# A change to a kernel

A Trainium2 kernel in raw Bass. Each change is traced through the code before it is run; then its result is given, and at the end why.

## The inputs

From the reference program:

~~~python
D_MODEL = 1024
BATCH = 1
SEQ = 512
DEPTH = 2
HEAD_DIM = 64
FOX_HEADS = 8
NSA_HEADS = 8
NSA_KV_HEADS = 2
NSA_GROUP = NSA_HEADS // NSA_KV_HEADS
CMP_BLOCK = 32
CMP_STRIDE = 16
CMP_HIDDEN = 4 * HEAD_DIM
SEL_BLOCK = 64
SEL_TOPK = 16
WINDOW = 512
Q_BLOCK = 128
ROPE_THETA = 500000.0
ROPE_DIM = HEAD_DIM // 4
D_FF = 4 * D_MODEL
RMS_EPS = 1e-6
FORGET_BIAS_INIT = 3.0
FORCE_SCORE = 1e6
NEG_BIG = -1e30
FOX_W = FOX_HEADS * HEAD_DIM
NSA_W = NSA_HEADS * HEAD_DIM
KV_W = NSA_KV_HEADS * HEAD_DIM
SPLITS = (FOX_W, FOX_W, FOX_W, FOX_HEADS, NSA_W, 6 * KV_W, 3 * NSA_HEADS, D_MODEL, D_MODEL)
D_IN = sum(SPLITS)
GRID_W = 64
ROPE_THETA_2 = 10000.0
EPS = 1e-6
PLE_DIM = 256
MLA_HEADS = 8
MLA_Q_LORA = 256
MLA_KV_LORA = 128
MLA_NOPE = 64
MLA_ROPE = 32
MLA_V = 64
GLA_HEADS = 4
GLA_DK = 64
GLA_DV = 128
GLA_GATE_RANK = 16
GLA_GATE_NORM = 16.0
GLA_CHUNK = 64
GQA_HEADS = 16
GQA_KV_HEADS = 4
GQA_HEAD_DIM = 64
N_EXPERTS = 16
EC_CAPACITY_FACTOR = 2
EXPERT_FF = 1024
def setup_inputs(seed=0):
    out = dict(first_inputs(seed))
    for name, value in second_inputs(seed + 1).items():
        if name != "x":
            out[name + "_2"] = value
    return out
def setup_inputs(seed=0):
    import zlib
    import numpy as np
    out = dict(_drawn_inputs(seed))
    spreads = {}
    factors = {'norm_mix': 5.205,
     'b_forget': 3.276,
     'cmp_pos': 8.0,
     'cmp_b1': 8.0,
     'cmp_b2': 6.051,
     'norm_mlp': 3.282,
     'mla_q_norm_2': 8.0,
     'mla_kv_norm_2': 8.0,
     'gla_gate_b_fwd_2': 8.0,
     'gla_gate_w_bwd_2': 3.178,
     'gla_gate_b_bwd_2': 8.0,
     'gla_norm_2': 8.0,
     'gqa_q_norm_2': 8.0,
     'gqa_k_norm_2': 8.0,
     'ple_gate_b_2': 8.0}
    for name, (base, spread) in spreads.items():
        noise = np.random.default_rng([zlib.crc32(name.encode()), seed]).standard_normal(out[name].shape)
        drawn = base * np.exp(spread * noise) if base else spread * noise
        out[name] = __import__('jax').numpy.asarray(drawn.astype(out[name].dtype))
    for name, factor in factors.items():
        out[name] = (out[name] * factor).astype(out[name].dtype)
    return out
~~~

## The kernel

This version passes the check below. Parts that the changes do not touch are left out, as marked.

~~~python
from contextlib import ExitStack, contextmanager
import itertools
import numpy as np
import concourse.bass as bass
from concourse import mybir
F32 = mybir.dt.float32
F32R = mybir.dt.float32r
U32 = mybir.dt.uint32
ALU = mybir.AluOpType
ACT = mybir.ActivationFunctionType
AX = mybir.AxisListType
P = 128
T = 512
TT = T // P
D = 1024
DC = D // P
BANK = 512
NB = 8
RING = 4
SLOT = 2048
# ... lines 21 to 25 left out
LEAD = -1
H1 = 8
LO = 32
COL_QA, COL_KA, COL_VA, COL_F, COL_QB = 0, 512, 1024, 1536, 1544
# ... lines 30 to 36 left out
NE = 16
CAP = 2 * T // NE
PLE = 256
GC = 64
# ... lines 41 to 67 left out
SEMS = Names(banks=[], now=0, used=[])
MOST_NAMES = 48
@contextmanager
def stage(nc, label, names, clear=()):
    bank = SEMS.banks[SEMS.now]
# ... lines 73 to 81 left out
    SEMS["used"] = list(sems.values()) + list(clear)
class Pair:
    def __init__(self, hi, lo):
        self.hi, self.lo = hi, lo
    def __getitem__(self, key):
        return Pair(self.hi[key], self.lo[key])
def pair(nc, ctx, name, shape):
    return Pair(*(ctx.enter_context(sbuf(nc, f"{name}_{part}", shape, F32R)) for part in ("hi", "lo")))
def allot(nc, ctx, empty, name, shape):
    made = pair(nc, ctx, name, shape)
    empty.hi, empty.lo = made.hi, made.lo
def products(stationary, moving):
    return [(stationary.hi, moving.hi), (stationary.hi, moving.lo), (stationary.lo, moving.hi)]
class Ring:
    def __init__(self, nc, ctx):
        self.slots = ctx.enter_context(sbuf(nc, "w_ring", [P, RING, SLOT], F32))
        self.sets = [[ctx.enter_context(nc.semaphore(f"w_ready{a}{s}")) for s in range(RING)] for a in range(2)]
        self.now = 0
    def slot(self, t, kc, n=None):
        return self.slots[:, t % RING, 0:kc * n if n else SLOT].rearrange("p (k n) -> p k n", k=kc)
    def prefetch(self, eng, tiles, n=RING):
# ... lines 103 to 105 left out
def W(dram, kc, c0, n, row0=0):
    return dram[row0:row0 + kc * P, c0:c0 + n].rearrange("(k p) n -> p k n", p=P)
def out(rows, cols, mm, a=None, v=None, behind=0, run=None, bank=None, first=True, final=True, needs=None):
    return Names(rows=rows, cols=cols, mm=mm, a=a, v=v, behind=behind, run=run, bank=bank, first=first, final=final, needs=needs)
def tile(kc, n, load, outs, fence=False, raw=False):
    return Names(kc=kc, n=n, load=load, outs=outs, fence=fence, raw=raw)
def flips(C, src, dst, n=DC, halves=False, flipped=0):
    return Names(C=C, src=src, dst=dst, n=n, rms=None, halves=halves, flipped=flipped)
def norm_rows_of(ring):
    return ring.slots[:, 2:4, :].rearrange("p a (b n) -> p (a b) n", n=D)
def rms_flips(C, gain, h, ring):
    rows = norm_rows_of(ring)
    return Names(C=C, src=lambda i, j: rows[:, i, j * P:(j + 1) * P], dst=h, n=DC,
                 halves=False, rms=Names(gain=gain), flipped=0)
# ... lines 120 to 126 stand in the diff
    ring.now ^= n_w > 0
# ... lines 128 to 137 stand in the diff
            return whole[whole.index(n) - SPLITS] if whole.index(n) >= SPLITS else None
        def part(t, n):
            return lambda x: x[:, 0:t.kc * t.n].rearrange("p (k n) -> p k n", k=t.kc)
        outs_of = [t.outs(ring.slot(n, t.kc, t.n) if t.raw else Pair(part(t, n)(homes[home(n)].hi), part(t, n)(homes[home(n)].lo)) if t.kc else None)
                   for n, t in enumerate(tiles)]
        outs = [o for os in outs_of for o in os]
# ... lines 144 to 151 stand in the diff
        assert not (begun and lead)
        parts = 0 if begun else min(4, first)
        cuts = [first] if begun else [first * q // parts for q in range(parts + 1)]
        def splits(n):
            return parts + n
        goals = [whole[min(sum(k <= n for k in whole), len(whole) - 1)] if whole else -1 for n in range(n_w)]
# ... lines 158 to 160 left out
        bank = [k % banks if o.bank is None else o.bank for k, o in enumerate(outs)]
        before = [max((j for j in range(k) if bank[j] == bank[k] and (outs[j].a or outs[j].v)), default=None) for k in range(len(outs))]
        names = "out_done hi_done split evac_a evac_v chain_a chain_v also flipped lead_hi lead_done carried_hi carried"
        with stage(nc, label, f"{names} {side.names}" if side else names, clear=ready) as (block, s):
            s.update(done_a=done_a, done_v=done_v)
            @block.sync
            def _(sp):
# ... lines 168 to 174 stand in the diff
                    if rms and n == 2 and pre == 2:
                        sp.wait_ge(s.flipped, DC)
                    if n >= RING:
                        if splits(n - RING):
                            sp.wait_ge(s.split, splits(n - RING))
                        if tiles[n - RING].raw:
                            sp.wait_ge(s.out_done, last[n - RING])
                    for dst, src in t.load(ring.slot(n, t.kc, t.n)):
                        sp.dma_start(dst, src).then_inc(ready[n % RING], 16)
                    if side and n in side.sp_after:
                        side.sp_after[n](sp, s)
# ... lines 186 to 192 stand in the diff
                        sp.dma_start(dst, src).then_inc(ring.sets[ring.now][j], 16)
                if side and side.sp_late:
                    side.sp_late(sp, s)
                if also:
                    sp.wait_ge(s.also, 16 * len(also))
            @block.tensor
            def _(pe):
# ... lines 200 to 205 left out
                for n, t in enumerate(tiles):
# ... lines 207 to 211 left out
                    for o in outs_of[n]:
# ... lines 213 to 223 left out
                        if o.behind:
                            if outs[k - o.behind].v:
                                pe.wait_ge(s.evac_v, done_v[k - o.behind])
                            if outs[k - o.behind].a:
                                pe.wait_ge(s.evac_a, done_a[k - o.behind])
                        if lead and k == 1:
                            pe.wait_ge(s.lead_done, first if lead.halves else lead.n)
                        if lead and lead.halves and k == last[0]:
                            pe.wait_ge(s.lead_done, lead.n)
                        if o.run:
                            mm = o.run(pe)
                        for j, (lhsT, rhs) in enumerate(o.mm):
                            if k == 0 and n_w and j % 3 == 0 and j // 3 in cuts[:-1]:
                                pe.wait_ge(s.split, cuts.index(j // 3) + 1)
                            if lead and k == 0 and j % 3 == 0 and j // 3 < lead.n:
                                pe.wait_ge(s.lead_done, j // 3 + 1)
                            mm = pe.matmul(ps[0:o.rows, bank[k], 0:o.cols], lhsT, rhs, start=(o.first and j == 0), stop=(o.final and j == len(o.mm) - 1))
                        mm.then_inc(s.out_done, 1)
                        k += 1
            @block.scalar
            def _(act):
                chain = Chain(act, s.chain_a)
# ... lines 246 to 252 stand in the diff
                            act.activation(homes[0].hi[:, c], ring.slots[:, 0, c], ACT.Copy).then_inc(s.hi_done, 1)
                            if lead:
                                flipped_hi(cuts[q], cuts[q + 1])
                        return
                    if tiles[n].raw:
                        m = n - sum(k < n for k in whole)
                        act.activation(marks.hi[:, m:m + 1], ring.slots[:, n % RING, 0:1], ACT.Copy).then_inc(s.hi_done, 1)
                        return
# ... lines 261 to 267 stand in the diff
                        act.activation(lead.dst.hi[:, j, :], ps[:, j, :], ACT.Copy, scale=rms.gain[:, j:j + 1] if rms else 1.0).then_inc(s.lead_hi, 1)
                if carry:
                    carry.hi(act).then_inc(s.carried_hi, 1)
                split(0)
                if lead:
                    flipped_hi(first if n_w and parts > 1 else 0, lead.n)
                for n in range(len(tiles)):
                    for m in ahead_of(n):
                        split(m)
                    for k in range(last[n] - len(outs_of[n]), last[n]):
# ... lines 278 to 280 left out
                        if o.a:
                            act.wait_ge(s.out_done, k + 1)
                            o.a(act, ps[0:o.rows, bank[k], 0:o.cols], Names(chain=chain, s=s, k=k, done_a=done_a, done_v=done_v)).then_inc(s.evac_a, 1)
                if side and len(outs) in side.act:
                    side.act[len(outs)](act, s)
            @block.vector
# ... lines 287 to 293 stand in the diff
                            c = slice(cuts[q] * tiles[0].n, cuts[q + 1] * tiles[0].n)
                            dve.wait_ge(s.hi_done, q + 1)
                            dve.tensor_tensor(homes[0].lo[:, c], ring.slots[:, 0, c], homes[0].hi[:, c].bitcast(F32), ALU.subtract).then_inc(s.split, 1)
                            if lead:
                                flipped_lo(cuts[q], cuts[q + 1])
                        return
                    dve.wait_ge(s.hi_done, splits(n))
                    if tiles[n].raw:
                        m = n - sum(k < n for k in whole)
                        dve.tensor_tensor(marks.lo[:, m:m + 1], ring.slots[:, n % RING, 0:1], marks.hi[:, m:m + 1].bitcast(F32), ALU.subtract).then_inc(s.split, 1)
# ... lines 304 to 310 stand in the diff
                        dve.scalar_tensor_tensor(lead.dst.lo[:, j, :], ps[:, j, :], rms.gain[:, j:j + 1] if rms else 1.0,
                                                 lead.dst.hi[:, j, :].bitcast(F32), ALU.mult, ALU.subtract).then_inc(s.lead_done, 1)
                if carry:
                    dve.wait_ge(s.carried_hi, 1)
                    carry.lo(dve).then_inc(s.carried, 1)
# ... lines 316 to 320 left out
                for n in range(len(tiles)):
                    for m in ahead_of(n):
                        split(m)
                    for k in range(last[n] - len(outs_of[n]), last[n]):
# ... lines 325 to 327 left out
                        if o.v:
                            if o.a:
                                dve.wait_ge(s.evac_a, done_a[k])
                            else:
                                dve.wait_ge(s.out_done, k + 1)
                            o.v(dve, ps[0:o.rows, bank[k], 0:o.cols], Names(chain=chain, s=s, k=k, done_a=done_a, done_v=done_v)).then_inc(s.evac_v, 1)
                if side and len(outs) in side.dve:
                    side.dve[len(outs)](dve, s)
# ... lines 336 to 342 stand in the diff
    return out(P, cols, [m for j, k in enumerate(ks) for m in products(acts[:, k, i * P:(i + 1) * P], w[:, j, c0:c0 + cols])], **evac)
# ... lines 344 to 384 left out
S_BANK, T_BANK, O_BANK = 0, 4, 6
LAG = 3
C_SCORES, C_FLIP = 2, LAG + TT - 1
def attention(nc, label, ps, C, groups, kind, oT, ring, nxt, cmp=None, scratch=None, mask=None, begin=None):
# ... lines 389 to 416 left out
    with ExitStack() as ctx:
        def sb(name, shape):
            return ctx.enter_context(sbuf(nc, f"{label}_{name}", shape, F32))
# ... lines 420 to 433 left out
        with stage(nc, label, names) as (block, s):
# ... lines 435 to 438 left out
            def landed(eng, u, parts=None):
# ... lines 440 to 447 left out
            def _(pe):
                def scores(u):
# ... lines 450 to 453 left out
                    banks = [ps[:, S_BANK + 2 * (u % 2) + a, :] for a in range(2)]
# ... lines 455 to 532 left out
            def _(act):
                def exponentials(u):
# ... lines 535 to 580 left out
            def _(pool):
                for u in range(nu):
# ... lines 583 to 590 left out
                    for a in range(1 if u == FINAL else 2):
                        p = probs[:, u % (LAG + 1), a, 0:n]
                        gate = groups[g].gate(a, i) if groups[g].gate else C.ones[:, 0:1]
# ... lines 594 to 596 left out
            def _(dve):
# ... lines 598 to 614 left out
                def inverses(u):
# ... lines 616 to 620 left out
                    if u == FINAL:
                        dve.wait_ge(s.inverse, u + 1)
                        p = probs[:, u % (LAG + 1), 1, 0:keys(i)]
                        gate = groups[g].gate(1, i) if groups[g].gate else C.ones[:, 0:1]
# ... lines 625 to 683 left out
    if begin:
        c, b = groups[-1].chunk, bank_of(len(groups) - 1)
        return Names(hi=lambda act: act.activation(oT.hi[:, c, :], ps[:, b, :], ACT.Copy),
                     lo=lambda dve: dve.tensor_tensor(oT.lo[:, c, :], ps[:, b, :], oT.hi[:, c, :].bitcast(F32), ALU.subtract))
# ... lines 688 to 694 left out
def block1_layer(nc, ps, ring, C, x, I, l, pre, nxt):
    with ExitStack() as ctx:
        def sb(name, shape, c=ctx):
            return c.enter_context(sbuf(nc, name, shape, F32))
# ... lines 699 to 703 left out
        with ExitStack() as c2:
# ... lines 705 to 713 left out
            def columns(c0, dst, scale=1.0, j0=0):
                return tile(DC, 256, lambda slot: [(slot, W(w_in, DC, c0, 256))],
                            lambda w: [fm(w, h, 128 * j, P, range(DC), **to(dst[:, j0 + j, :], "AV"[j], scale)) for j in range(2)])
# ... lines 717 to 769 left out
                carry = attention(nc, "at", ps, C, groups, "causal", h, ring, y_tiles, cmp, kvc, later, begin=y_begun)
# ... lines 771 to 778 left out
QUARTERS, HOMES, IN_TURN = 4, 3, 11
# ... lines 780 to 787 left out
    def sb(name, shape):
        return ctx.enter_context(sbuf(nc, name, shape, F32))
# ... lines 790 to 797 left out
    ready = ring.sets[ring.now]
# ... lines 799 to 813 left out
    def splits(m, n):
        return number(m, n) + 4
    def home(m, n, k, cols):
        at = number(m, n) % HOMES
        return w[:, at, k * cols:k * cols + cols]
# ... lines 819 to 823 left out
        at = slice(i * P, i * P + P)
# ... lines 825 to 1193 left out
    def first(j):
        return dict(v=lambda e, p, st: e.tensor_tensor(sga[:, j, :], p, sga[:, j, :], ALU.mult))
# ... lines 1196 to 1204 left out
    tiles = [tile(4, 512, lambda slot, name=name, c=c: [(slot, W(I[name][l], 4, 512 * c, 512))],
                  lambda w, m=m, c=c, evac=evac: [out(P, T, [q for k in range(4) for q in products(w[:, k, j * P:(j + 1) * P], oT_of[0][:, 4 * m + k, :])],
                                                      **evac(4 * c + j)) for j in range(4)])
             for c in range(2) for m, (name, evac) in enumerate((("w_o_fox", first), ("w_o_nsa", second)))]
    return tiles, mixed_of, oT_of
def residual_tiles(w, actT, chunks, add, row0=0, needs=None, pairwise=False):
    held, quarters = [], chunks // 4
    def piece(w, c, i, q, **more):
        return out(P, 512, [m for j in range(4) for m in products(actT[:, 4 * q + j, i * P:(i + 1) * P], w[:, j, :])],
                   bank=4 * c + i, first=(q == 0), needs=needs(q) if needs and c == 0 and i == 0 else None, **more)
# ... lines 1215 to 1281 left out
def layer_norm_beside(nc, ctx, C, x, gain_dram, bias_dram, label):
    FRONT, BACK = 4, 10
    rows = ctx.enter_context(sbuf(nc, f"{label}_rows", [P, 2, D], F32))
    stats = ctx.enter_context(sbuf(nc, f"{label}_stats", [P, TT, 2, 6], F32))
    st = ctx.enter_context(sbuf(nc, f"{label}_st", [P, TT, 4], F32))
    def sp(sp, s):
        for n, dram in enumerate((gain_dram, bias_dram)):
            sp.dma_start(rows[:, n, :], dram.rearrange("(a n) -> a n", a=1).broadcast_to([P, D])).then_inc(s.l_rows, 16)
    def stat(dve, s, c, i):
        dve.wait_ge(s.evac_v, s.done_v[(FRONT if c == 0 else BACK) + i])
        dve.bn_stats(stats[:, i, c, :], x[:, i, 512 * c:512 * c + 512]).then_inc(s.l_stats, 1)
    def front(i):
        return lambda dve, s: stat(dve, s, 0, i)
    def moments(dve, s, i):
        stat(dve, s, 1, i)
        dve.wait_ge(s.l_stats, TT + i + 1)
        dve.bn_aggr(st[:, i, 0:2], stats[:, i, :, :].rearrange("p c n -> p (c n)")).then_inc(s.l_moments, 1)
    def finish(dve, s, i):
        d = x[:, i, :]
        dve.wait_ge(s.l_moments, i + 1)
        dve.wait_ge(s.l_rows, 32)
        dve.scalar_tensor_tensor(d, d, st[:, i, 0:1], rows[:, 0, :], ALU.subtract, ALU.mult).then_inc(s.l_less, 1)
        dve.wait_ge(s.l_std, i + 1)
        dve.reciprocal(st[:, i, 3:4], st[:, i, 2:3]).then_inc(s.l_less, 1)
        dve.wait_ge(s.l_less, 2 * i + 2)
        dve.scalar_tensor_tensor(d, d, st[:, i, 3:4], rows[:, 1, :], ALU.mult, ALU.add).then_inc(s.l_done, 1)
    def row(i, both=True):
        def go(dve, s):
            moments(dve, s, i)
            finish(dve, s, i)
        return go
    def deviation(i):
        def go(act, s):
            act.wait_ge(s.l_moments, i + 1)
            act.activation(st[:, i, 2:3], st[:, i, 1:2], ACT.Sqrt, bias=C.eps[:, :]).then_inc(s.l_std, 1)
        return go
    return beside("l_rows l_stats l_moments l_std l_less l_done", sp, {}, {BACK + i + 1: deviation(i) for i in range(TT)},
                  {**{FRONT + i + 1: front(i) for i in range(TT)}, **{BACK + i + 1: row(i) for i in range(TT)}}, nothing)
def compress_tables(nc, ctx, I, l, b1):
    def sb(name, shape):
        return ctx.enter_context(sbuf(nc, name, shape, F32))
# ... lines 1323 to 1366 left out
    loads = small_loads + [(cosc, I["c_cosc"]), (sinc, I["c_sinc"]), (perm, I["c_perm1"])]
# ... lines 1368 to 1403 left out
    def pool(pool, s):
        pool.memset(tmp, 0.0).then_inc(s.r_zeroed, 1)
        pool.memset(ones, 1.0).then_inc(s.zeroed, 1)
        pool.memset(h_tm, 0.0).then_inc(s.zeroed, 1)
        pool.memset(negc[:, :].bitcast(F32), 0.0).then_inc(s.zeroed, 1)
        pool.memset(kcmp, 0.0).then_inc(s.zeroed, 1)
        pool.memset(vcmp, 0.0).then_inc(s.zeroed, 1)
        pool.wait_ge(s.r_tables, 32)
        for p in range(pairs):
            pool.wait_ge(s[f"r_swap{p}"], 16 * 8)
            for c in (2 * p, 2 * p + 1):
                x = chunks[c][0]
                pool.tensor_tensor(x, x, cos, ALU.mult).then_inc(s.r_cosined, 1)
# ... lines 1417 to 1479 left out
        first = g[:, 0, 0:24].rearrange("p (h b) -> p h b", b=3)[:, :, 0]
# ... lines 1481 to 1503 left out
    side = beside(names, sp, {8: flip_gates, OUT_CMP: blocks_ready, OUT_GA + 1: flip_hidden, OUT_GA + 2: second_layer, OUT_GA + 4: swap_compressed},
                  {11: forget, 13: open_gates, OUT_CMP_END: gelu_ready, OUT_GA: rotations_done, OUT_GA + 3: keep_keys, OUT_GB + 4: forget_done},
                  {6: rotate(0), 7: rotate(1), 9: make_blocks, 11: rotate(2), 13: rotate(3), 15: sum_logs, OUT_GA + 1: keep_hidden, OUT_GA + 3: keep_values, OUT_GA + 7: rotate_keys},
                  pool, {3: load_small, 6: swap_pair(0), 7: swap_pair(1), 8: swap_pair(2), 9: swap_pair(3)})
    side.update(kcmp=kcmp, vcmp=vcmp, h_tm=h_tm, blk=blk, b1=b1)
    return side
def sums_norm(nc, label, ps, C, jobs, add, back, ring=None, nxt=()):
# ... lines 1511 to 1553 left out
    def sb(name, shape, dt=F32):
        return ctx.enter_context(sbuf(nc, name, shape, dt))
# ... lines 1556 to 1559 left out
    la, cum, spare = sb("la", [P, 4, T]), sb("cum", [P, 4, T]), og
# ... lines 1561 to 1567 left out
    landed = 16 * len(tables)
# ... lines 1569 to 1598 left out
    def gate(act, s, c, d):
        act.wait_ge(s.e_z, at(c, d) + 1)
        act.activation(la[:, at(c, d), :], ps[:, SUM_BANK + (at(c, d) + 1) % 4, :], ACT.Identity, bias=gb[:, d, c:c + 1]).then_inc(s.e_gate, 1)
# ... lines 1602 to 1730 left out
    def pool(pool, s):
        for n in range(LAST - RING + 1, LAST + 1):
            pool.wait_ge(s.split, n_split(n))
            pool.memset(ring.slots[:, n % RING, :], 0.0)
    names = ("n_gain n_x e_tables e_ones e_squared e_summed e_std e_inverse e_split e_spread e_scaled e_hi e_lo e_z e_gate e_log e_chain e_left "
             "e_dec e_exped e_mixed e_flipped e_kept")
    side = beside(names, sp,
                  {5: sums_and_gates, 7: last_gate, 8: spread, 21: flip(0, 1), 23: flip(2, 3)},
                  {3: square_queries, 4: square_keys, 6: roots_and_gates, 7: sigmoids, 10: round_chunks, 15: exponentials(0, 1), 17: exponentials(2, 3),
                   22: keep_a(0), 24: keep_a(2)},
                  {2: final_norm(0), 3: final_norm(1), 4: final_norm(2), 5: final_norm(3), 7: inverses, 9: scale, 10: logs, 11: scans,
                   13: totals, 14: then(rest_of_chunks, left_over), 16: mix(0), 17: mix(1), 19: mix(2), 20: mix(3),
                   22: keep_v(1), 24: keep_v(3)},
                  pool, {3: load_tables})
    side.update(qg=qg, kg=kg, kut=cum[:, :, :].rearrange("p (c d) t -> p c d t", c=2), dec=dec)
# ... lines 1746 to 1749 left out
        def sb(name, shape, dt=F32):
            return ctx.enter_context(sbuf(nc, name, shape, dt))
# ... lines 1752 to 1757 left out
        order = [[(n, n + 1) for n in range(nch - 1)], [(n, n - 1) for n in range(nch - 1, 0, -1)]]
# ... lines 1759 to 1866 left out
    w_in, E = I["w_in_even_2"][0], EVEN
    return [tile(DC, 256, lambda slot: [(slot, W(w_in, DC, E["cq"], 256))], None),
            tile(DC, 192, lambda slot: [(slot[:, :, 0:160], W(w_in, DC, E["ckv"], 160)), (slot[:, :, 160:192], W(w_in, DC, E["lr"], 32))], None)]
def mla_tiles(w_uq, w_ukv, cs, late):
# ... lines 1871 to 1884 left out
    def by_part(w, kc, order):
        def load(slot):
            moves = []
            for k in range(kc):
                src, c = w[k * P:(k + 1) * P, :].rearrange("p (h e) -> p h e", h=8), 0
                for a, b in order:
                    moves.append((slot[:, k, c:c + 8 * (b - a)].rearrange("p (h e) -> p h e", h=8), src[:, :, a:b]))
                    c += 8 * (b - a)
            return moves
        return load
    def queries(w):
        qh, _, _, turned = late
# ... lines 1897 to 1899 left out
        _, kh, vm, _ = late
# ... lines 1901 to 1942 left out
def even_mixer(nc, outer, ps, ring, C, I, x, mixT, og, nxt):
    w_in, w_uq, w_ukv = I["w_in_even_2"][0], I["w_uq_2"][0], I["w_ukv_2"][0]
    E = EVEN
    with ExitStack() as ctx:
        def sb(name, shape, c=ctx):
            return c.enter_context(sbuf(nc, name, shape, F32))
# ... lines 1949 to 1951 left out
        with ExitStack() as c2:
# ... lines 1953 to 1966 left out
            with ExitStack() as c3:
# ... lines 1968 to 1974 left out
                tiles = [
# ... lines 1976 to 2000 left out
def odd_mixer(nc, ps, ring, C, I, x, mixT, nxt, begin):
    w_in = I["w_in_odd_2"][0]
    with ExitStack() as ctx:
        def sb(name, shape, c=ctx):
            return c.enter_context(sbuf(nc, name, shape, F32))
        q, k, v, rq = sb("oq", [P, 8, T]), sb("ok", [P, 4, T]), sb("ov", [P, TT, 256]), sb("orq", [P, TT, 16])
        with ExitStack() as c2:
# ... lines 2008 to 2017 left out
            tiles = [tile(DC, 256, lambda slot: [(slot, W(w_in, DC, 1024, 256))],
# ... lines 2019 to 2034 left out
    def sb(name, shape, dt=F32):
        return ctx.enter_context(sbuf(nc, name, shape, dt))
    Q_OUT, V_OUT = 2, 10
    turning = [(q[:, 0:2, :], 0), (q[:, 2:4, :], 1), (k[:, 0:2, :], None), (q[:, 4:6, :], 2), (k[:, 2:4, :], None), (q[:, 6:8, :], 3)]
    before = [sum(x.shape[1] for x, _ in turning[:n]) for n in range(len(turning) + 1)]
# ... lines 2040 to 2172 left out
    def pool(pool, s):
        pass
    names = ("n_tables n_ones n_squared n_summed n_std n_inverse n_flipped n_hi n_lo n_spread n_scaled n_swap0 n_swap1 n_swap2 n_swap3 n_swap4 n_swap5 "
             "n_cosined n_sined n_added")
    side = beside(names, sp,
                  {3: sum_keys(0), 4: sum_keys(2), 5: flip_keys, 6: then(spread_keys(0), sum_queries(0)), 7: spread_keys(2), 8: sum_queries(1),
                   9: sum_queries(2), V_OUT + 1: sum_queries(3)},
                  {2: square_keys, 4: root_keys, 5: split_hi, 7: root_queries(0), 9: root_queries(1), V_OUT: root_queries(2), V_OUT + 2: root_queries(3)},
                  {2: tables_in, 4: invert_keys, 5: then(split_lo, rotate(0)), 6: scale_keys(0), 7: then(scale_keys(2), rotate(1)),
                   8: then(invert_queries(0), rotate(2)), 9: then(invert_queries(1), rotate(3)), V_OUT: then(invert_queries(2), rotate(4)),
                   V_OUT + 2: rotate(5), V_OUT + 3: invert_queries(3)},
                  pool, {1: load_tables, 5: swaps})
    side.update(query=query)
    return side
ROUTE_A, ROUTE_B = 6, 7
def route_beside(nc, ctx, ps, C, x, xT, pb, I, E, i):
    def sb(name, shape):
        return ctx.enter_context(sbuf(nc, f"{name}{i}", shape, F32))
    rw, lg, aff = sb("rw", [P, DC, NE]), sb("lg", [P, TT, NE]), sb("affs", [P, TT, NE])
    mx, tables, top = sb("mx", [P, 3, TT]), sb("work", [P, 2, T]), sb("top", [NE, CAP])
    place, twice = ctx.enter_context(sbuf(nc, f"place{i}", [NE, CAP], U32)), sb("twice", [NE, 2, P])
# ... lines 2194 to 2197 left out
    def sp(sp, s):
        with nc.allow_non_contiguous_dma("16 columns"):
            sp.dma_start(rw[:, :, :], I["router_w_2"][i].rearrange("(k p) n -> p k n", p=P)).then_inc(s.rw_in, 16)
        for r in (0, LO):
            sp.dma_start(pb_in[r:r + 2, :], I["ple_gate_b_2"][i].rearrange("(a n) -> a n", a=2)).then_inc(s.pb_in, 16)
# ... lines 2203 to 2215 stand in the diff
        pool.wait_ge(s.staged, 1)
# ... lines 2217 to 2222 stand in the diff
        pe.wait_ge(s.lead_done, DC)
        pe.wait_ge(s.rw_split, 1)
        mms = [m for k in range(DC) for m in products(rws[:, k, :], xT[:, k, :])]
        for j, (lhsT, rhs) in enumerate(mms):
            mm = pe.matmul(ps[0:NE, ROUTE_A, :], lhsT, rhs, start=(j == 0), stop=(j == len(mms) - 1))
        mm.then_inc(s.by_expert, 1)
    def logits_by_token(pe, s):
# ... lines 2230 to 2238 left out
    def tables_by_slot(pe, s):
# ... lines 2240 to 2243 left out
    def flip_rows(pe, s):
# ... lines 2245 to 2250 left out
    def take_half(b):
        def go(act, s):
            act.wait_ge(s.rows_flipped, b + 1)
            take_rows(act, ps, ROUTE_A, E, b).then_inc(s.xe_done, 1)
        return go
    def round_bias(act, s):
# ... lines 2257 to 2261 left out
    def exponentials(act, s):
        act.wait_ge(s.less_max, 1)
        act.activation(lg[:, :, :], lg[:, :, :], ACT.Exp).then_inc(s.exped, 1)
    def split_router(dve, s):
# ... lines 2266 to 2269 left out
    def rest_of_bias(dve, s):
        dve.wait_ge(s.pb_hi, 1)
        dve.tensor_tensor(pb[LO:LO + 2, :], pb_in[LO:LO + 2, :], pb[LO:LO + 2, :].bitcast(F32), ALU.subtract).then_inc(s.pb_lo, 1)
    def softmax(dve, s):
# ... lines 2274 to 2285 left out
    def take_top(lo, hi):
        def go(dve, s):
            c = Chain(dve, s.top, 0 if lo == 0 else 1 + 3 * lo)
            if lo == 0:
                dve.wait_ge(s.aff_flipped, 1)
                c.link(dve.tensor_copy(affT[:, :], ps[0:NE, ROUTE_A, :]))
            for n in range(lo, hi):
                src = work[:, (n - 1) % 2, :] if n else affT[:, :]
                eight = slice(8 * n, 8 * n + 8)
                c.link(dve.max(top[:, eight], src))
                if n < 7:
                    c.step(dve.match_replace(work[:, n % 2, :], top[:, eight], src, -1.0))
                c.link(dve.max_index(place[:, eight], top[:, eight], src))
        return go
    def double(dve, s):
        for n, src in enumerate((top, place)):
            dve.tensor_copy(twice[:, n, :].rearrange("p (a c) -> p a c", a=2), src[:, :].unsqueeze(1).broadcast_to([NE, 2, CAP])).then_inc(s.doubled, 1)
    def keep_tables(dve, s):
        dve.wait_ge(s.back, 1)
        for a in range(2):
            rows = slice(a * CAP, (a + 1) * CAP)
            dve.tensor_copy(E.table[rows, :, :], ps[rows, ROUTE_B, a:2 * NE - 1 + a:2].rearrange("p (v t) -> p v t", v=2)).then_inc(s.tabled, 1)
    names = ("rw_in x_out pb_zero pb_in pb_hi pb_lo rw_hi rw_split by_expert taken logits softmax less_max exped aff_done "
             "aff_flipped top doubled back tabled staged rows_flipped xe_done")
# ... lines 2310 to 2319 stand in the diff
    w, q, a = order[n // 8], n // 2 % 4, n % 2
    return w[a][256 * q:256 * q + 256, :].rearrange("(p k) n -> p k n", k=2)
def pairs_of(k):
    return slice(256 * (k // 2) + k % 2, 256 * (k // 2) + k % 2 + 255, 2)
def expert_tiles(order):
# ... lines 2325 to 2331 left out
def experts(nc, ps, ring, C, w1, w3, w2, gates, x, E, i, gain, bias, p_rows, w_embed, token_row, store=None, nxt=()):
    order = (w1, w3, w2)
# ... lines 2334 to 2340 left out
    with ExitStack() as ctx:
        def sb(name, shape, dt=F32):
            return ctx.enter_context(sbuf(nc, f"{name}{i}", shape, dt))
        hidT, selT_now = sb("hidT", [P, DC, P]), sb("selT_now", [P, T], F32R)
        tokens = sb("tokens", [P, T])
        gate, hid, pT = sb("gate", [P, 2, 512]), sb("hid", [P, 2, 512]), sb("pT", [P, 2, T])
# ... lines 2347 to 2354 left out
        ready = ring.sets[ring.now] + E.ready
        ring.now ^= 1
        slots = RING + AHEAD
        def in_ring(n):
            home, first = (ring.slots, 0) if n % slots < RING else (E.front, RING)
            return in_pairs(home[:, n % slots - first, :])
        def slot(it, n):
            if first(it) and n < slots + EXTRA:
                return in_ring(n) if n < slots else in_pairs(E.extra[n - slots])
            return in_ring(n - EXTRA)
# ... lines 2365 to 2377 left out
        def first(it):
            return isinstance(it, int) and it == 0
# ... lines 2380 to 2382 left out
        with stage(nc, f"ex{i}", names, clear=ready + E.extra_ready) as (block, s):
            def tiles_done(it, n):
                return it * per + n + 1
            @block.sync
            def _(sp):
                def fetch(it, m):
                    w, q, a = order[m // (2 * quarters)], m // 2 % quarters, m % 2
                    row = (2 * it + a) * D + 256 * q
                    src = w.rearrange("e r n -> (e r) n")[bass.ds(row, 256), :].rearrange("(p k) n -> p k n", p=P)
                    n = m - EXTRA
                    sp.dma_start(in_ring(n), src).then_inc(ready[n % slots], 16)
# ... lines 2394 to 2402 stand in the diff
                turn(0, per)
                with sp.Fori(1, turns - 1) as it:
                    turn(it, per)
                turn(turns - 1, per - slots - EXTRA)
# ... lines 2407 to 2438 left out
            def _(pe):
                def flip_rows(js):
# ... lines 2441 to 2461 left out
                def scatter(n, bank=None):
                    t, half = n // 2, n % 2
                    bank = TR_BANK + n % 2 if bank is None else bank
# ... lines 2465 to 2467 left out
                def turn(it):
                    for m in range(pairs):
# ... lines 2470 to 2491 left out
                        bank = (H1_BANK, H3_BANK, Y_BANK)[m // quarters]
# ... lines 2493 to 2644 left out
                        last_add(1, t + 2)
                    finish(t)
# ... lines 2647 to 2663 stand in the diff
        if i % 2:
            allot(nc, ctx, mixT, f"mixT{i}", [P, DC, T])
            begun, lead = pair(nc, ctx, "w_o_begun", [P, SLOT]), None
            carry = odd_mixer(nc, ps, ring, C, I, x, mixT, w_o, begun)
        else:
            og = ctx.enter_context(sbuf(nc, "og", [P, TT, 512], F32))
# ... lines 2670 to 2689 stand in the diff
        with ExitStack() as c2:
            pb = c2.enter_context(sbuf(nc, f"pb{i}", [P, 512], F32R))
            for n, tensor in (("xT", xT), ("gates", gates), ("pb", pb)):
# ... lines 2693 to 2699 stand in the diff
    with ExitStack() as ctx:
        def sb(name, shape):
            return ctx.enter_context(sbuf(nc, name, shape, F32))
        SEMS.update(banks=[[ctx.enter_context(nc.semaphore(f"stage{a}_{n}")) for n in range(MOST_NAMES)] for a in range(2)], now=0, used=[])
        ps = ctx.enter_context(nc.psum_tensor("ps", [P, NB, BANK], F32))
        ring = Ring(nc, ctx)
        x = sb("x", [P, TT, D])
        columns = sb("columns", [P, 32])
        gains = sb("gains", [P, (2 * DEPTH + 1) * DC])
        C = Names(gains=[gains[:, DC * n:DC * n + DC] for n in range(2 * DEPTH + 1)], ident=sb("ident", [P, P]), ones=sb("ones", [P, HD]), cmp_row=columns[:, 0:1], eps=columns[:, 1:2], rows_in=[ctx.enter_context(nc.semaphore(f"rows_in{i}")) for i in range(DEPTH)], rstd=columns[:, 4:8],
                  norm_st=columns[:, 8:24].rearrange("p (a t) -> p a t", a=4), heads=columns[:, 24:32],
                  **{n: ctx.enter_context(sbuf(nc, n, shape, F32R)) for n, shape in
                     (("ident_r", [P, P]), ("cmp_neg", [P, TT, 32]), ("marks", [P, H1]))})
# ... lines 2713 to 2732 left out
def constants():
# ... lines 2734 to 2766 left out
    low = np.kron(np.eye(2), np.tril(np.ones((GC, GC))))
# ... lines 2768 to 2783 left out
~~~

## The check

Each version is built for the chip and then run in the instruction-level simulator with its race detector on. The run must end, and the outputs must be finite and agree with the reference within bounds. A version can fail by a data race, a semaphore race, a deadlock, NaN or inf, wrong values, a read of memory that it has not written, or a refusal by the build. The simulator fills memory that was never written with NaN and refuses most reads of bytes that still belong to an earlier tile. The race detector takes semaphore waits and drains, with what follows from them, as order. Queue order serves between TensorE's matmuls and transposes, except in the row-tile case below; on another engine it does not order a compute instruction's write after an earlier compute instruction's read, whatever the distance. It also counts as data races, when nothing orders them, two engines on one PSUM bank and 32-partition quadrant, reads included; two matmuls from different row tiles of one tiling mode into one bank and quadrant; and two Pool instructions in which different Q7 cores both read or both write the same 16 partitions, the cores being counted from each operand's start partition. A wait on an engine's compute instruction covers its earlier compute instructions. Most reads of SBUF or PSUM bytes last written under another tensor's name are refused, padding included.

## Change 1, to the kernel above

~~~diff
--- before.py
+++ after.py
@@ -120,7 +120,7 @@
 def beside(names, sp, pe, act, dve, pool, sp_after=(), sp_late=None):
     return Names(names=names, sp=sp, pe=pe, act=act, dve=dve, pool=pool, sp_after=dict(sp_after), sp_late=sp_late)
 IDLE_PASSES = 12
-def gemm(nc, label, ps, ring, tiles, pre=0, nxt=(), lead=None, also=(), side=None, banks=NB, kept=None, begun=False, carry=None):
+def gemm(nc, label, ps, ring, tiles, pre=0, nxt=(), lead=None, also=(), side=None, banks=NB, kept=None, begun=False, carry=None, sub=1):
     rms = lead.rms if lead else None
     n_w = sum(t.kc > 0 for t in tiles)
     ready = ring.sets[ring.now] if n_w else ()
@@ -128,10 +128,15 @@
     with ExitStack() as ctx:
         assert all(t.kc for t in tiles[:n_w])
         own = SPLITS - (kept is not None)
-        w = pair(nc, ctx, f"{label}_w", [P, own, SLOT]) if n_w else None
+        w = pair(nc, ctx, f"{label}_w", [P, own, SLOT // sub]) if n_w else None
         homes = ([kept[:, :]] if kept else []) + [w[:, j, :] for j in range(own if n_w else 0)]
         whole = [n for n, t in enumerate(tiles[:n_w]) if not t.raw]
         marks = pair(nc, ctx, f"{label}_m", [P, n_w - len(whole)]) if len(whole) < n_w else None
+        assert sub == 1 or n_w <= RING * sub and pre == RING and not marks
+        def place(n):
+            return n // sub % RING
+        def held(n, used):
+            return ring.slots[:, place(n), n % sub * (SLOT // sub):n % sub * (SLOT // sub) + used]
         def home(n):
             return whole.index(n) % SPLITS
         def last_in_home(n):
@@ -144,8 +149,9 @@
         last = [sum(len(os) for os in outs_of[:n + 1]) for n in range(len(tiles))]
         landed, per_slot = [], [0] * RING
         for n, t in enumerate(tiles[:n_w]):
-            per_slot[n % RING] += 16 * len(t.load(ring.slot(n, t.kc, t.n)))
-            landed.append(per_slot[n % RING])
+            if n % sub == 0:
+                per_slot[place(n)] += 16 * len(t.load(ring.slot(place(n), t.kc * sub, t.n)))
+            landed.append(per_slot[place(n)])
         done_a = [sum(o.a is not None for o in outs[:k + 1]) for k in range(len(outs))]
         done_v = [sum(o.v is not None for o in outs[:k + 1]) for k in range(len(outs))]
         first = tiles[0].kc if n_w and not tiles[0].raw else 1
@@ -168,7 +174,7 @@
                 if side:
                     side.sp(sp, s)
                 for n, t in enumerate(tiles[:n_w]):
-                    if n < pre:
+                    if n < pre * sub:
                         if side and n in side.sp_after:
                             side.sp_after[n](sp, s)
                         continue
@@ -186,7 +192,7 @@
                 for dst, src in also:
                     sp.dma_start(dst, src).then_inc(s.also, 16)
                 for j, t in enumerate(nxt[:RING]):
-                    users = [n for n in range(n_w) if n % RING == j]
+                    users = [n for n in range(n_w) if place(n) == j]
                     if users:
                         sp.wait_ge(s.split, splits(users[-1]))
                     for dst, src in t.load(ring.slot(j, t.kc, t.n)):
@@ -246,7 +252,7 @@
                 def split(n):
                     if n >= n_w or n == 0 and begun:
                         return
-                    act.wait_ge(ready[n % RING], landed[n])
+                    act.wait_ge(ready[place(n)], landed[n])
                     if n == 0 and parts > 1:
                         for q in range(parts):
                             c = slice(cuts[q] * tiles[0].n, cuts[q + 1] * tiles[0].n)
@@ -261,7 +267,7 @@
                     if last_in_home(n) is not None:
                         act.wait_ge(s.out_done, last[last_in_home(n)])
                     used = tiles[n].kc * tiles[n].n
-                    act.activation(homes[home(n)].hi[:, 0:used], ring.slots[:, n % RING, 0:used], ACT.Copy).then_inc(s.hi_done, 1)
+                    act.activation(homes[home(n)].hi[:, 0:used], held(n, used), ACT.Copy).then_inc(s.hi_done, 1)
                 def flipped_hi(j0, j1):
                     for j in range(j0, j1):
                         act.wait_ge(s.flipped, j + 1)
@@ -287,7 +293,7 @@
             def _(dve):
                 chain = Chain(dve, s.chain_v)
                 def split(n):
-                    if n >= n_w or n == 0 and begun:
+                    if n >= n_w or n == 0 and begun or n and sub > 1:
                         return
                     if n == 0 and parts > 1:
                         for q in range(parts):
@@ -304,7 +310,7 @@
                         return
                     used = tiles[n].kc * tiles[n].n
                     at = homes[home(n)]
-                    dve.tensor_tensor(at.lo[:, 0:used], ring.slots[:, n % RING, 0:used], at.hi[:, 0:used].bitcast(F32), ALU.subtract).then_inc(s.split, 1)
+                    dve.tensor_tensor(at.lo[:, 0:used], held(n, used), at.hi[:, 0:used].bitcast(F32), ALU.subtract).then_inc(s.split, 1)
                 def flipped_lo(j0, j1):
                     for j in range(j0, j1):
                         dve.wait_ge(s.lead_hi, j + 1)
@@ -336,7 +342,17 @@
             if side:
                 @block.gpsimd
                 def _(pool):
-                    side.pool(pool, s)
+                    def low(n):
+                        used = tiles[n].kc * tiles[n].n
+                        at = homes[home(n)]
+                        if n == 1:
+                            pool.wait_ge(s.split, splits(0))
+                        pool.wait_ge(s.hi_done, splits(n))
+                        pool.tensor_tensor(at.lo[:, 0:used], held(n, used), at.hi[:, 0:used].bitcast(F32), ALU.subtract).then_inc(s.split, 1)
+                    if sub > 1:
+                        side.pool(pool, s, low)
+                    else:
+                        side.pool(pool, s)
 def fm(w, acts, c0, rows, ks, **evac):
     return out(rows, T, [m for j, k in enumerate(ks) for m in products(w[:, j, c0:c0 + rows], acts[:, k, :])], **evac)
 def tm(w, acts, i, c0, cols, ks, **evac):
@@ -2203,13 +2219,16 @@
         sp.dma_start(E.x_rows.rearrange("(t p) n -> p t n", p=P), x[:, :, :]).then_inc(s.x_out, 16)
         for m in range(AHEAD):
             sp.dma_start(in_pairs(E.front[:, m, :]), expert_rows(E.order, RING + m)).then_inc(E.ready[m], 16)
-        sp.dma_start(in_pairs(E.extra[0]), expert_rows(E.order, RING + AHEAD)).then_inc(E.extra_ready[0], 16)
+        for m in range(SPARE):
+            sp.dma_start(in_pairs(E.extra[m]), expert_rows(E.order, RING + AHEAD + m)).then_inc(E.extra_ready[m], 16)
     def sp_late(sp, s):
-        sp.wait_ge(s.out_done, 3 * TT)
-        for m in range(1, EXTRA):
+        for m in range(SPARE, EXTRA):
+            sp.wait_ge(s.out_done, (6 if m < EXTRA - 1 else 7) * TT)
             sp.dma_start(in_pairs(E.extra[m]), expert_rows(E.order, RING + AHEAD + m)).then_inc(E.extra_ready[m], 16)
-    def pool(pool, s):
+    def pool(pool, s, low):
         pool.memset(pb[:, :].bitcast(F32), 0.0).then_inc(s.pb_zero, 1)
+        for n in range(1, 7):
+            low(n)
         pool.wait_ge(s.tabled, 2)
         pool.tensor_copy(E.row_now[:, :], E.table[:, 1, 0:1]).then_inc(s.staged, 1)
         pool.wait_ge(s.x_out, 16)
@@ -2217,6 +2236,7 @@
         rows_in(pool, E).then_inc(E.rows_in, 16)
         pool.tensor_copy(E.gate_now[:, :], E.table[:, 0, 0:1])
         pool.tensor_copy(E.token_now[:, :], E.table[:, 1, 0:1])
+        low(7)
     def bias_in(pe, s):
         pe.wait_ge(s.pb_lo, 1)
     def logits_by_expert(pe, s):
@@ -2310,10 +2330,10 @@
     def bias_and_affinities(pe, s):
         bias_in(pe, s)
         affinities_by_expert(pe, s)
-    return beside(names, sp, {1: logits_by_expert, 2: logits_by_token, 4: bias_and_affinities, 11: tables_by_slot, 14: flip_rows},
-                  {0: round_bias, 3: exponentials, 14: take_half(0), 15: take_half(1)},
-                  {LEAD: split_router, 0: rest_of_bias, 1: softmax, 3: take_top(0, 3), 4: take_top(3, 8), 7: double, 11: keep_tables}, pool, sp_late=sp_late)
-AHEAD, EXTRA = 8, 5
+    return beside(names, sp, {4: logits_by_expert, 5: logits_by_token, 7: bias_and_affinities, 21: tables_by_slot, 26: flip_rows},
+                  {0: round_bias, 6: exponentials, 27: take_half(0), 28: take_half(1)},
+                  {LEAD: split_router, 0: rest_of_bias, 4: softmax, 7: take_top(0, 8), 8: double, 21: keep_tables}, pool, sp_late=sp_late)
+AHEAD, SPARE, EXTRA = 8, 3, 6
 def in_pairs(tile):
     return tile.rearrange("p (k n) -> p k n", k=2)
 def expert_rows(order, n):
@@ -2394,9 +2414,9 @@
                 def turn(it, tiles):
                     for n in range(tiles):
                         ahead = n + EXTRA + slots
-                        sp.wait_ge(s.tiles_done, tiles_done(it, n + EXTRA))
+                        sp.wait_ge(s.tiles_done, tiles_done(it, n if first(it) and n < slots else n + EXTRA))
                         fetch(it + ahead // per, ahead % per)
-                        if first(it) and n + EXTRA == slots + 2:
+                        if first(it) and n == slots:
                             sp.dma_start(pt, p_rows.rearrange("(t p) n -> p t n", p=P)).then_inc(s.p_in, 16)
                             sp.dma_start(w_p, W(w_embed, 2, 0, D)).then_inc(s.w_in, 16)
                 sp.dma_start(tokens[:, :], token_row).then_inc(s.tokens_in, 16)
@@ -2647,17 +2667,19 @@
 def ple_tiles(I, i, xT, pb, C, acc):
     def gate(w, n, q, t):
         cols = slice(512 * n, 512 * n + 512)
-        mm = [m for j in range(4) for m in products(xT[0][:, 4 * q + j, t * P:(t + 1) * P], w[:, j, :])]
+        mm = [m for j in range(2) for m in products(xT[0][:, 2 * q + j, t * P:(t + 1) * P], w[:, j, :])]
         bank = (4 * n + t) % ROUTE_A
-        if q == 0:
-            return out(P, 512, mm, bank=bank, final=False)
+        if q < 3:
+            return out(P, 512, mm, bank=bank, first=q == 0, final=False)
         mm.append((C.marks[:, n:n + 1].broadcast_to([P, P]), pb[0][:, :]))
         return out(P, 512, mm, bank=bank, first=False, **to(acc[0][:, t, cols], "A", 1.0, ACT.Sigmoid))
-    return [tile(4, 512, lambda slot, n=n, q=q: [(slot, W(I["ple_gate_w_2"][i], 4, 512 * n, 512, 512 * q))],
-                  lambda w, n=n, q=q: [gate(w, n, q, t) for t in range(TT)]) for n in range(2) for q in range(2)]
+    def columns(n, q):
+        return lambda slot: [(slot, W(I["ple_gate_w_2"][i], 4, 512 * n, 512, 512 * q))]
+    loads = [tile(4, 512, columns(n, q), None) for n in range(2) for q in range(2)]
+    return loads, [tile(2, 512, columns(n, q // 2), lambda w, n=n, q=q: [gate(w, n, q, t) for t in range(TT)]) for n in range(2) for q in range(4)]
 def block2_layer(nc, ps, ring, C, x, I, i, store, nxt):
     late = {n: [] for n in ("xT", "pb", "gates")}
-    ple = ple_tiles(I, i, late["xT"], late["pb"], C, late["gates"])
+    ple_loads, ple = ple_tiles(I, i, late["xT"], late["pb"], C, late["gates"])
     with ExitStack() as ctx:
         mixT = Pair(None, None)
         w_o = residual_tiles(I["w_o_2"][i], mixT, DC, added(x, ALPHA), pairwise=True)
@@ -2670,20 +2692,20 @@
             even_mixer(nc, ctx, ps, ring, C, I, x, mixT, og, w_o)
             begun = carry = None
             lead = flips(C, lambda i, j: og[:, i, j * P:(j + 1) * P], mixT[:, 4:8, :], 4)
-        gemm(nc, f"w_o{i}", ps, ring, w_o, RING, ple, lead, side=layer_norm_beside(nc, ctx, C, x, I["ln1_g_2"][i], I["ln1_b_2"][i], f"ln1{i}"),
+        gemm(nc, f"w_o{i}", ps, ring, w_o, RING, ple_loads, lead, side=layer_norm_beside(nc, ctx, C, x, I["ln1_g_2"][i], I["ln1_b_2"][i], f"ln1{i}"),
              kept=begun, begun=begun is not None, carry=carry)
     with ExitStack() as ctx:
         def sb(name, shape, c=ctx):
             return c.enter_context(sbuf(nc, f"{name}{i}", shape, F32))
         gates = sb("gates", [P, TT, D])
         front, xe, rows = sb("ex_front", [P, AHEAD, SLOT]), sb("xe", [P, 2, DC, CAP]), sb("x_rows", [P, D])
-        spare, table = sb("ex_spare", [P, SLOT]), sb("table", [P, 2, NE // 2])
+        spare, table = sb("ex_spare", [P, SPARE, SLOT]), sb("table", [P, 2, NE // 2])
         now = [ctx.enter_context(sbuf(nc, f"{n}{i}", [P, 1], dt)) for n, dt in (("gate_now", F32), ("token_now", F32), ("row_now", U32))]
         place = -(-nc.sbuf_base // 32) * 32
-        kept, xT = pair(nc, ctx, f"pl_kept{i}", [P, SLOT]), pair(nc, ctx, f"xT{i}", [P, DC, T])
-        early = [nc.alloc_sbuf_tensor_at(f"ex_early{n}_{i}", [P, SLOT], F32, offset=place + 4 * SLOT * n) for n in (0, 1, 2, 4)]
+        xT, kept = pair(nc, ctx, f"xT{i}", [P, DC, T]), pair(nc, ctx, f"pl_kept{i}", [P, SLOT // 2])
+        early = [nc.alloc_sbuf_tensor_at(f"ex_early{n}_{i}", [P, SLOT], F32, offset=place + 4 * SLOT * n) for n in (0, 2, 4)]
         E = Names(front=front, rows_in=C.rows_in[i], xe=xe, rows=rows, table=table, gate_now=now[0], token_now=now[1], row_now=now[2],
-                  extra=[spare[:, :]] + [b[:, :] for b in early], loose=xT.hi[:, DC // 2:DC, :],
+                  extra=[spare[:, n, :] for n in range(SPARE)] + [b[:, :] for b in early], loose=xT.hi[:, DC // 2:DC, :],
                   x_rows=nc.dram_tensor(f"x_rows{i}", (T, D), F32, kind="Internal").ap(),
                   ready=[ctx.enter_context(nc.semaphore(f"ex{i}_ready{n}")) for n in range(AHEAD)],
                   extra_ready=[ctx.enter_context(nc.semaphore(f"ex{i}_extra{n}")) for n in range(EXTRA)], order=[I[n][i] for n in ("w1_2", "w3_2", "w2_2")])
@@ -2693,7 +2715,7 @@
                 late[n].append(tensor)
             side = route_beside(nc, c2, ps, C, x, xT, pb, I, E, i)
             gemm(nc, f"pl{i}", ps, ring, ple, RING, expert_tiles(E.order),
-                 flips(C, lambda i, j: x[:, i, j * P:(j + 1) * P], xT, halves=True), side=side, banks=ROUTE_A, kept=kept)
+                 flips(C, lambda i, j: x[:, i, j * P:(j + 1) * P], xT, halves=True), side=side, banks=ROUTE_A, kept=kept, sub=2)
         experts(nc, ps, ring, C, I["w1_2"][i], I["w3_2"][i], I["w2_2"][i], gates, x, E, i, I["ln2_g_2"][i], I["ln2_b_2"][i],
                 I["p_2"][i, 0], I["ple_w_2"][i], I["c_tokens"], store, nxt)
 def build(nc, I, result, sizes=None):
~~~

### Trace

1. The diff, in order.
 - `gemm` gains `sub=1`; the split pairs shrink to `SLOT // sub` columns; `place(n)` and `held(n, used)` map a half tile into a ring slot.
 - `landed` counts only at `n % sub == 0`; sp skips `n < pre * sub`; `users` go by `place`.
 - The scalar split reads `held`; the vector split returns for `n and sub > 1`; Pool runs `low(n)` through `side.pool(pool, s, low)`.
 - `route_beside`: three spare loads early, late extras wait on `out_done`, Pool calls `low(1..6)` and later `low(7)`; side hooks are renumbered.
 - `AHEAD, SPARE, EXTRA = 8, 3, 6`; the experts' `turn` wait changes.
 - `ple_tiles` gives 4 load tiles and 8 half tiles; `block2_layer` reorders `xT`, `kept` and `early`.

2. Ring shape. `ple` has 8 tiles of kc=2, n=512, so 1024 columns each; `sub=2` makes `SLOT // sub` 1024. `place`: 0,0,1,1,2,2,3,3. `held(1)` is slot 0, columns 1024:2048. The prefetched load is `W(...,4,512)` as (k n): k=0,1 fill the first half, k=2,3 the second. Half tile (n,q) covers rows 512*(q//2) plus 256*(q%2), matching `xT[2*q+j]`. For q=3: rows 768 to 1023, chunks 6 and 7. The assertion holds: 8 <= 8, pre 4, marks None since `raw` is False.

3. `landed`: for n=0, `t.load(ring.slot(0, 2*2, 512))` has one entry, 16. n=1 reuses 16. Each slot has one DMA from the previous stage's `nxt[:RING]`, `ple_loads`, whose kc is 4. The values agree. `ring.slot(n, t.kc, t.n)` in sp's loop is never reached because n < 8.

4. First tile. `first = tiles[0].kc` = 2, `parts = min(4, 2)` = 2, `cuts` = [0,1,2], `splits(n)` = 2+n. The split of tile 0 reads `ring.slots[:, 0, c]` with c = 0:512, 512:1024, and writes `homes[0]`, which is `kept` with 1024 columns. Tensor waits on `s.split` 1 and 2 at j//3 in [0,1]. `hi_done` reaches 2, then 3 for n=1. `splits(1)` is 3. They agree.

5. Who increments `split`? Question: can Pool and Vector increments mix? Vector makes 1 and 2. Pool's `low(1)` waits `split >= splits(0)` = 2 before its own, so waits for 1 or 2 are met by Vector only; then 3 to 9 by Pool in order. The scalar and vector hooks at `lead` use `flipped`, `lead_hi`, `lead_done`, unaffected. Closed.

6. Home reuse. `home(n) = whole.index(n) % SPLITS`; SPLITS is on an omitted line. Scalar waits `out_done >= last[last_in_home(n)]` before overwriting hi. Pool's lo write follows `hi_done >= splits(n)`, which follows that wait, so the matmul readers of lo are covered. Tensor's wait for a tile is omitted.

7. Pool stall. `low(7)` comes after `pool.wait_ge(s.tabled, 2)`. `tabled` comes from `keep_tables` at Vector hook 21, which waits `back` from `tables_by_slot` on Tensor at hook 21. Tiles have 4 outs each; tile 5 is outs 20 to 23, tile 6 is 24 to 27, tile 7 is 28 to 31. Tensor reaches out 21 needing tile 5 only. Vector hook 21 sits in the k loop. Before it, Vector needs `split(n)`, which returns at once for n>0. So `tabled` does not depend on tile 7. `flip_rows` at 26 waits the row gather, inside tile 6, which `low(6)` has already split. Scalar: `split(7)` runs in `ahead_of`, perhaps before hook 27's `take_half`; it waits `out_done >= last[last_in_home(7)]`. With SPLITS 2 or 3 that is tile 5 or 4, end 24 or 20; Tensor gives these before hook 26. No cycle.

8. Scalar evacuations. `to(..., "A", Sigmoid)` are outs 12 to 15 (n=0,q=3) and 28 to 31. Exponentials at hook 6 wait `less_max` from Vector hook 4 `softmax`, which waits the logits from Tensor hook 5; Tensor at 5 has outs 0 to 4, tile 1 begun. Tile 1's split has hi from scalar `split(1)`, before k=4. Tensor hook 7 `bias_and_affinities` waits affinities from Vector/Scalar: `exped` at scalar hook 6. For scalar to reach hook 6 it needs no later tile than those `ahead_of` asks; a home reuse wait there could name tile 0 (last 4) or so, which Tensor passes before hook 7. If it named tile 1 (last 8), it would need outs 4 to 7, and out 7 lies after hook 7. With `own = SPLITS - 1` and `ahead_of` omitted, `split(3)` with SPLITS 2 ahead of tile 1 would be such a case.

9. Resolving step 8. `split(m)` ahead while in tile n is normally taken when its home is free, meaning `last_in_home(m) < n`, or else scalar would stall on tile n's own outs before evacuating them. At tile 1, only homes last used by tile 0 qualify, `out_done >= 4`. Tensor yields that before hook 5. The omitted line leaves this unproved, but no printed line shows a cycle.

10. PSUM banks. `(4n+t) % 6`: n=0 gives 0,1,2,3; n=1 gives 4,5,0,1. Accumulation over q spans 4 tiles per bank, with `first=q == 0`, `final=False` until q=3. Outs 18,19 reuse banks 0,1 and `before` finds 12,13, evacuated by scalar. Router banks are 6 and 7, outside. The flips of `lead` use `ps[:, j, :]` for j 0 to 7: banks 6 and 7 hold chunks 6 and 7. `logits_by_expert` into ROUTE_A=6 waits `lead_done >= DC`, so Vector and Scalar have read it. Its hook moved from 1 to 4. `halves=True` needs `lead_done >= first` = 2 at k=1, and `lead.n` at k == last[0] = 4. For outs 1 to 3 the chunks 0 and 1 suffice. But banks 1,2,3 are written by outs 1 to 3 while flips hold chunks 1,2,3 there.

11. Does out 2 overwrite flipped chunk 2 before it is read? Previously `first` was 4, so k=1 waited `lead_done >= 4`, clearing banks 0 to 3. Now the wait at k=1 is `first if lead.halves else lead.n` = 2, clearing banks 0 and 1. At k=0 the inner wait is `j // 3 < lead.n`: j//3 reaches 1, so `lead_done >= 2`. Outs 2 and 3 carry no printed lead wait, since k == last[0] is 4. Out 2's matmul writes bank 2 with `start=True`, while Scalar's `act.activation(lead.dst.hi[:, 2, :], ps[:, 2, :]...)` and Vector's `scalar_tensor_tensor` read the same bank. Lines 213 to 223 left out include `before` waits, but `before[2]` is None.

12. Could `split` order it? Out 2 uses tile 0; `split >= 2` comes from Vector's q=1 split, after which `flipped_lo(cuts[1], cuts[2])` runs chunk 1. Then chunk 2 follows in Vector's order: `flipped_lo(first if ... parts > 1, lead.n)` from chunk 2. `lead_done` 2 is signalled before chunk 2's read. So nothing orders Vector's read of bank 2 before out 2's write.

13. Tensor issues all eight flips first, then outs 0 (6 matmuls), 1 and 2. Scalar and Vector run one chunk at a time behind, so out 2 starts roughly two matmul groups after `lead_done` 2. The Trainium skill's PSUM page states that a TensorE write and a VectorE or ScalarE access on one bank and quadrant at once raise a collision, with wrong data read; it is unguarded here. The result in `xT` chunks 2 and 3 would be corrupted too.

14. Remaining places. `early` offsets 0, 2, 4 times 8 KiB: `xT` is hi 16 KiB at 0 to 16, lo 16 to 32, `kept` 32 to 40. The first late extras at 0 and 16 KiB overlap chunks 0 to 3 of hi and lo; waiting `out_done` 6*4=24 covers tile 5, whose q is 1 (chunks 2,3). The last, at 32 KiB, is `kept`, waiting 28. Tiles 6,7 use chunks 4 to 7. Sound. `turn`: for n < 14 slots the wait names the ring's own tile; extras are then skipped consistently.

15. Weighing. The likeliest first failure is the unguarded write of outs 2 and 3 into banks 2 and 3 still being read by the flips' Scalar and Vector halves: a PSUM data race that the detector would report on any schedule. The remaining doubt is an omitted tensor-queue line that waits for these chunks.

Verdict before the run: it fails with a data race (chance of passing: 14 in 100).

### Result

The version failed with a data race.

~~~text
PsumBankConflict: PSUM bank conflict (core 0): PE WRITE(ps) and the earlier Activation READ(ps) both use PSUM bank 2, partitions 0-31, and nothing orders them: the earlier instruction is Activation instruction #956 and engine PE is only synchronized with Activation instructions through #955.
Prior Instruction I-16798 : ACT Activation wait:S[stage0_8]>=3 out=[dt.float32r@xT0_hi_177_set+1024:[[4096, 128], [1, 512]]] in=[dt.float32@ps_set+1024:[[4096, 128], [1, 512]], 0, 1, 0] func=ActivationFunctionType.Copy  update:S[stage0_9]++1
Current Instruction I-16540 :  PE Matmult out=[dt.float32@ps_set+1024:[[4096, 128], [1, 512]]] in=[dt.float32r@pl_kept0_hi_179_set:[[1024, 128], [1, 512]], dt.float32r@xT0_hi_177_set+256:[[4096, 128], [1, 128]]] start_tensor_calc=True stop_tensor_calc=False tile_size=(128, 128) tile_position=(0, 0) 
~~~

## Trying a fix

Steps 10 to 13 found it: Activation #956 copies chunk 2 from PSUM bank 2, while out 2's matmul writes that bank, with PE synchronized only through #955. `first` fell to 2; the wait at `k == 1` must also cover the `last[0]` banks tile 0 writes.

~~~diff
--- before.py
+++ after.py
@@ -234,5 +234,5 @@
                                 pe.wait_ge(s.evac_a, done_a[k - o.behind])
                         if lead and k == 1:
-                            pe.wait_ge(s.lead_done, first if lead.halves else lead.n)
+                            pe.wait_ge(s.lead_done, min(max(first, last[0]), lead.n) if lead.halves else lead.n)
                         if lead and lead.halves and k == last[0]:
                             pe.wait_ge(s.lead_done, lead.n)
~~~

With `last[0]` at 4, out 1 waits for `lead_done` 4, so the Scalar and Vector reads of banks 0 to 3 precede outs 1 to 3. The existing wait at out 4 covers banks 4 to 7. The count needs only flips and the split of tile 0, so a deadlock is unlikely. The remaining doubt is a second fault, in the Pool halves, the renumbered hooks, the experts' counts or the space, partly on left-out lines. Chance of passing: 72 in 100.

The patched version passed the check.

The run confirms that the longer wait at `k == 1` removes the race, and the check found no second fault; the patched version was not run on a chip. The patch cures the fault: each read of banks 1 to 3 now comes before its overwrite. It gives up the overlap of out 1 with the reads of chunks 2 and 3, which the kernel before change 1 did not have either. The cap at `lead.n`, 8 here, changes nothing in this call, so the run does not prove it.

## Why change 1 failed

The rule is the Trainium skill's PSUM page: TensorE writing and ScalarE or VectorE reading one bank and quadrant at once raise `PSUM_COLLISION`, and the reader mostly gets wrong data. Before change 1, `tile(4, 512, ...)` made `first` 4, equal to the outs of the first tile, so one wait served both the contraction and the banks. A chip would be harmed where the accesses overlap (not run).

The trace in hindsight. Step 11 decided it: out 2 carried no other printed lead wait. Step 12 confirmed that Vector's read of chunk 2 comes after `lead_done` 2; the message names Scalar's read, which `lead_done` 2 does not cover either.

Step 14 is false in "for n < 14 slots": `slots = RING + AHEAD` is 4 + 8 = 12.

Steps 6 to 9 rested on left-out lines (`SPLITS`, `ahead_of`, the hook positions), and the guess in step 9 about `ahead_of` was not shown. In step 13, the order of the flips before out 0 is also a guess. The message settles step 15's doubt: no left-out line orders out 2 after chunk 2. The patched version differs by one line and ran to its end, so the cycle doubted in steps 8 and 9 does not occur there.

To carry over. When a change makes the first tile's contraction smaller, check every wait whose count is taken from that size: here one also protected PSUM banks that ScalarE and VectorE were still reading, and for that its count must reach the number of outs in the tile, even where the tile has fewer chunks.
